# A change to a kernel

A Trainium2 kernel in Tile. Each change is traced through the code before it is run; then its result is given, and at the end why.

## The inputs

From the reference program:

~~~python
D_MODEL = 2048
BATCH = 1
SEQ = 256
DEPTH = 1
GRID_W = 64
CTX_LEN = 256
EPS = 1e-6
ATT_HEADS = 16
ATT_KV_HEADS = 4
ATT_GROUP = ATT_HEADS // ATT_KV_HEADS
ATT_HEAD_DIM = 128
ATT_WIDTH = ATT_HEADS * ATT_HEAD_DIM
ATT_KV_WIDTH = ATT_KV_HEADS * ATT_HEAD_DIM
WINDOW = 128
Q_BLOCK = 128
ROPE_BASE = 10000.0
HG_HEADS = 16
HG_EXPAND = 128
HG_HEAD_V = 128
HG_FDIM = HG_HEADS * HG_EXPAND
HG_VDIM = HG_HEADS * HG_HEAD_V
CHUNK = 64
LB_REST_INIT = 1.5
N_BRANCH = 2
OFF_ATT_Q = 0
OFF_ATT_K = OFF_ATT_Q + ATT_WIDTH
OFF_ATT_V = OFF_ATT_K + ATT_KV_WIDTH
OFF_ATT_G = OFF_ATT_V + ATT_KV_WIDTH
OFF_HG_Q = OFF_ATT_G + ATT_WIDTH
OFF_HG_FF = OFF_HG_Q + HG_FDIM
OFF_HG_FB = OFF_HG_FF + HG_FDIM
OFF_HG_I = OFF_HG_FB + HG_FDIM
OFF_HG_G = OFF_HG_I + HG_VDIM
OFF_MERGE = OFF_HG_G + HG_VDIM
IN_COLS = OFF_MERGE + N_BRANCH * D_MODEL
kernel_name = 'hybrid_hgrn2_swa_sink_block'
_drawn_inputs = setup_inputs
def setup_inputs(seed: int = 0) -> dict:
    key = jax.random.key(seed)
    ks = jax.random.split(key, 17)
    f32 = jnp.float32
    nrm = lambda k, shape: jax.random.normal(k, shape, dtype=f32)
    return {
        'x': nrm(ks[0], (BATCH, SEQ, D_MODEL)),
        'c': nrm(ks[1], (BATCH, D_MODEL)),
        'ctx': nrm(ks[2], (BATCH, CTX_LEN, D_MODEL)),
        'c_ctx': nrm(ks[3], (D_MODEL,)),
        'w_ada': nrm(ks[4], (DEPTH, D_MODEL, 3 * D_MODEL)) * (0.5 * D_MODEL ** -0.5),
        'b_ada': nrm(ks[5], (DEPTH, 3 * D_MODEL)) * 0.02,
        'norm_gain': 1.0 + 0.02 * nrm(ks[6], (DEPTH, D_MODEL)),
        'w_in': nrm(ks[7], (DEPTH, D_MODEL, IN_COLS)) * D_MODEL ** -0.5,
        'b_merge': nrm(ks[8], (DEPTH, N_BRANCH, D_MODEL)) * 0.02,
        'lb_logits_fwd': (0.1 * nrm(ks[9], (DEPTH + 1, HG_FDIM))).at[-1].add(LB_REST_INIT),
        'lb_logits_bwd': (0.1 * nrm(ks[10], (DEPTH + 1, HG_FDIM))).at[-1].add(LB_REST_INIT),
        'hgrn_norm_gain': 1.0 + 0.02 * nrm(ks[11], (DEPTH, HG_VDIM)),
        'w_o_hgrn': nrm(ks[12], (DEPTH, HG_VDIM, D_MODEL)) * HG_VDIM ** -0.5,
        'sink_logits': nrm(ks[13], (DEPTH, ATT_HEADS)) * 0.5,
        'w_o_attn': nrm(ks[14], (DEPTH, ATT_WIDTH, D_MODEL)) * ATT_WIDTH ** -0.5,
        'w_out': nrm(ks[15], (DEPTH, D_MODEL, D_MODEL)) * D_MODEL ** -0.5,
        'final_norm_gain': 1.0 + 0.02 * nrm(ks[16], (D_MODEL,)),
    }
def setup_inputs(seed=0):
    import zlib
    import numpy as np
    out = dict(_drawn_inputs(seed))
    spreads = {}
    factors = {'ctx': 6.502,
     'c_ctx': 3.121,
     'b_ada': 5.965,
     'norm_gain': 8.0,
     'b_merge': 21.596,
     'lb_logits_fwd': 2.936,
     'lb_logits_bwd': 2.984,
     'hgrn_norm_gain': 39.943,
     'sink_logits': 8.0,
     'final_norm_gain': 8.418}
    for name, (base, spread) in spreads.items():
        noise = np.random.default_rng([zlib.crc32(name.encode()), seed]).standard_normal(out[name].shape)
        drawn = base * np.exp(spread * noise) if base else spread * noise
        out[name] = jnp.asarray(drawn.astype(out[name].dtype))
    for name, factor in factors.items():
        out[name] = (out[name] * factor).astype(out[name].dtype)
    return out
~~~

## The kernel

This version passes the check below. Parts that the changes do not touch are left out, as marked.

~~~python
from contextlib import ExitStack
import concourse.bass as bass
import concourse.tile as tile
from concourse import mybir
from concourse._compat import with_exitstack
F32 = mybir.dt.float32
F32R = mybir.dt.float32r
U8 = mybir.dt.uint8
AF = mybir.ActivationFunctionType
ALU = mybir.AluOpType
PSUM = bass.MemoryType.PSUM
P = 128
D = 2048
T = 256
KT = D // P
HD = 128
EPS = 1e-6
NEG = -3.0e38
PRIO = 100000
C_Q, C_K, C_V, C_G = 0, 2048, 2560, 3072
C_HQ, C_FF, C_FB, C_HI, C_HG = 5120, 7168, 9216, 11264, 13312
C_MA, C_MB = 15360, 17408
K_ID = 0
K_COS = 128
K_SIN = K_COS + 2 * HD
K_TRI = K_SIN + 2 * HD
K_END = K_TRI + 2 * P
LEVELS = (1, 2, 4, 8, 16)
@with_exitstack
def block_kernel(ctx: ExitStack, tc: tile.TileContext, x, c, cx, c_ctx, w_ada, b_ada, norm_gain, w_in,
# ... lines 31 to 33 left out
    def pl(name, bufs=1, **kw):
        return tc.tile_pool(name=name, bufs=bufs, **kw)
    few = ctx.enter_context(pl("few", side="right"))
    fp = ctx.enter_context(pl("fp", side="right"))
    pad = ctx.enter_context(pl("pad"))
    base = ctx.enter_context(pl("base"))
    wp = ctx.enter_context(pl("wp"))
    pj = ctx.enter_context(pl("pj", 4, space=PSUM))
    ps = ctx.enter_context(pl("ps", 1, space=PSUM))
    dram = ctx.enter_context(pl("dram", space=bass.MemoryType.DRAM))
    def row_bcast(src, n):
        return bass.AP(src.tensor, src.offset, [[0, P], [1, n]])
    def wload(w, row0, nk, col0, ncol, rp=None):
        raw = (rp or wp).tile([P, 1024], F32, tag="raw", name="raw", bufs=8 if rp else 5)
        rv = raw[:, : len(col0) * nk * ncol].rearrange("p (g k c) -> p g k c", g=len(col0), k=nk)
        for g, co in enumerate(col0):
            nc.sync.dma_start(rv[:, g], w[row0: row0 + nk * P, co: co + ncol].rearrange("(k p) c -> p k c", p=P))
        return raw, rv
    last_lo = [None]
    def wchunk(w, row0, nk, col0, ncol):
        cl = col0 if isinstance(col0, tuple) else (col0,)
        raw, rv = wload(w, row0, nk, cl, ncol)
        h = wp.tile([P, 1024], F32R, tag="wh", name="wh", bufs=3)
        lo = wp.tile([P, 1024], F32R, tag="wl", name="wl", bufs=3)
        n = len(cl) * nk * ncol
        with tc.high_priority(PRIO):
            act.activation(h[:, :n], raw[:, :n], AF.Copy)
            last_lo[0] = dve.tensor_tensor(lo[:, :n], raw[:, :n], h[:, :n].bitcast(F32), op=ALU.subtract).ins
        parts = [(h[:, g * nk * ncol: (g + 1) * nk * ncol].rearrange("p (k c) -> p k c", k=nk),
                  lo[:, g * nk * ncol: (g + 1) * nk * ncol].rearrange("p (k c) -> p k c", k=nk)) for g in range(len(cl))]
        return parts if isinstance(col0, tuple) else parts[0]
    def mm3(o, s, m, first, last):
        pe.matmul(o, s[0], m[0], start=first, stop=False)
        pe.matmul(o, s[0], m[1], start=False, stop=False)
        pe.matmul(o, s[1], m[0], start=False, stop=last)
    def mm_high_first(parts):
        for o, s, m, first, _ in parts:
            pe.matmul(o, s[0], m[0], start=first, stop=False)
            pe.matmul(o, s[1], m[0], start=False, stop=False)
        for o, s, m, _, last in parts:
            pe.matmul(o, s[0], m[1], start=False, stop=last)
    def bank(name="pj"):
        return pj.tile([P, 512], F32, tag="pj", name=name)
    def proj_tok_g(w, col0, src, toks):
        banks = [bank() for _ in toks]
        for k0 in range(0, KT, 2):
            h, lo = wchunk(w, k0 * P, 2, col0, 512)
            mm_high_first([(banks[i], src(k0 + j, t), (h[:, j, :], lo[:, j, :]), k0 + j == 0, k0 + j == KT - 1)
                           for j in range(2) for i, t in enumerate(toks)])
            yield len(toks) * 6 * 512
        return banks
    def result(g):
        while True:
            try:
                next(g)
            except StopIteration as e:
                return e.value
    def proj_tok(*a):
        return result(proj_tok_g(*a))
    def proj_col_chunk(banks, ch, k0, ntok, nk=4, j0=0):
        h, lo = ch
        for i in range(2):
            cs = slice(i * P, (i + 1) * P)
            for j in range(j0, j0 + nk):
                kt = k0 + j
                mm3(banks[i][:, :ntok], (h[:, j, cs], lo[:, j, cs]), (xH[:, kt, :ntok], xL[:, kt, :ntok]),
                    kt == 0, kt == KT - 1)
    def proj_col_g(w, col0):
        banks = [bank() for _ in range(2)]
        for k0 in range(0, KT, 4):
            proj_col_chunk(banks, wchunk(w, k0 * P, 4, col0, 256), k0, 512)
            yield 24 * 512
        return banks
    def proj_col_x_g(w, col0):
        banks = [bank() for _ in range(2)]
        for k0 in range(0, KT, 4):
            h, lo = wchunk(w, k0 * P, 4, col0, 256)
            parts = [(banks[i], slice(i * P, (i + 1) * P), j) for j in range(4) for i in range(2)]
            for o, cs_, j in parts:
                pe.matmul(o.rearrange("p (a t) -> p a t", a=2), h[:, j, cs_], xHL[:, :, k0 + j, :T],
                          start=k0 + j == 0, stop=False)
            for o, cs_, j in parts:
                pe.matmul(o[:, :T], lo[:, j, cs_], xH[:, k0 + j, :T], start=False, stop=k0 + j == KT - 1)
            yield 24 * T
        return banks
    def halves_sum(bank_, tag, bufs):
        o = base.tile([P, 512], F32, tag=tag, name="hsum", bufs=bufs)
        act.activation(o[:, :T], bank_[:, T:], AF.Copy)
        dve.tensor_tensor(o[:, :T], bank_[:, :T], o[:, :T], op=ALU.add)
        return o[:, :T]
    cs = few.tile([P, K_END], F32, name="cs")
    ident = cs[:, K_ID: K_ID + P]
    mk = pad.tile([P, len(LEVELS), 32], U8, name="mk")
    crow = pad.tile([48, P], F32, name="crow")
    pad.tile([P, 88], F32, name="space0")
    mhalf = pad.tile([P, 8], F32, name="mhalf")
    pool.memset(mhalf, -0.5)
    xHL = base.tile([P, 2, KT, 512], F32R, tag="xHL", name="xHL")
    xH, xL = xHL[:, 0], xHL[:, 1]
    cols = pad.tile([P, P], F32, name="cols")
    lbc = pad.tile([P, 4, 16], F32, name="lbc")
    turn = [0]
    def alt():
        turn[0] ^= 1
        return f"al{turn[0] + 1}"
    def rstd_of(ss, n, rs):
        w = ss.shape[1]
        pool.tensor_scalar(rs, ss, 1.0 / n, EPS, op0=ALU.mult, op1=ALU.add)
        pool.tensor_tensor(rs, rs, mhalf[:, :w], op=ALU.pow)
    def x_st(kt, t):
        sl = slice(t * P, (t + 1) * P)
        return xH[:, kt, sl], xL[:, kt, sl]
    def gate_chunk(acc, g, k0):
        cc = cg[:, k0: k0 + 1]
        if k0 == 0:
            dve.tensor_scalar(acc, wg, cc, None, op0=ALU.mult)
        else:
            dve.scalar_tensor_tensor(acc, wg, cc, acc, op0=ALU.mult, op1=ALU.add)
    def gate_end(acc, g):
        tq = ps.tile([P, 512], F32, tag="o" if g == 2 else "tp", name="tqg")
        for q in range(4):
            pe.transpose(tq[:, q * P: (q + 1) * P], acc[:, q * P: (q + 1) * P], ident)
        red = pad.tile([P, 4], F32, tag="redg", name="redg")
        dve.tensor_reduce(red, tq.rearrange("p (q k) -> p q k", q=4), mybir.AxisListType.X, ALU.add)
        gv = gcol[:, 4 * g: 4 * g + 4]
        dve.tensor_tensor(gv, red, gv, op=ALU.add)
    def forget(banks, d, h0, F):
        for i in range(2):
            sg = base.tile([P, 512], F32, tag="sm", name="sg", bufs=3)
            act.activation(sg, banks[i], AF.Sigmoid)
            dve.tensor_scalar(F[:, i, :], sg, lbc[:, 2 + d, h0 + i: h0 + i + 1],
                              lbc[:, d, h0 + i: h0 + i + 1], op0=ALU.mult, op1=ALU.add)
    cg = pad.tile([P, KT], F32, name="cg")
    gcol = few.tile([P, KT], F32, name="gcol")
    few.tile([P, 16], F32, name="space1")
    gate_rows = dram.tile([KT, P], F32, name="gate_rows")
    F_dr = [[dram.tile([P, 1024], F32, name=f"F{d}_{n}") for n in range(8)] for d in range(2)]
    v_dr = [[dram.tile([P, 1024], F32, name=f"v{g}_{t}") for t in range(2)] for g in range(4)]
    hg_dr = [dram.tile([P, 1024], F32, name=f"hg{g}") for g in range(4)]
    ma_dr = [dram.tile([P, 1024], F32, name=f"ma{n}") for n in range(4)]
    mb_dr = [dram.tile([P, 1024], F32, name=f"mb{n}") for n in range(4)]
    kv_dr = [[dram.tile([P, 1024], F32, name=f"kv{i}_{t}") for t in range(2)] for i in range(2)]
    qr_dr = [dram.tile([P, 1024], F32, name=f"qr{j}") for j in range(4)]
    q_dr = [[dram.tile([P, 1024], F32, name=f"q{j}_{z}") for z in range(2)] for j in range(4)]
    ag_dr = [dram.tile([P, 1024], F32, name=f"ag{j}") for j in range(4)]
    FIRST = (("F0", 2), ("F1", 1), ("F0", 2))
    with pl("st", reuse_waits="tile") as st:
        acc0 = fp.tile([P, 2, 512], F32, tag="acc", name="acc0")
        cT = acc0[:, 1, :].rearrange("p (k r) -> p k r", r=32)
        mod = st.tile([P, 2, KT, 2], F32, name="mod")
        rows = st.tile([48, P], F32, name="rows")
        rows2 = st.tile([80, P], F32, name="rows2")
        csig = st.tile([32, P], F32, name="csig")
        ssx = st.tile([P, 4], F32, name="ssx")
        ssy = st.tile([P, 4, 4], F32, name="ssy")
        rsx = st.tile([P, 4], F32, name="rsx")
        st.tile([P, 32], F32, name="space")
        X = st.tile([P, 4, D], F32, name="X")
        rv = lambda a: a.rearrange("(r p) -> r p", p=P)
        with tc.high_priority(3 * PRIO):
# ... lines 194 to 201 left out
            tp = ps.tile([P, 512], F32, tag="tp", name="tp")
# ... lines 203 to 209 left out
        tp = ps.tile([P, 512], F32, tag="tp", name="tp")
# ... lines 211 to 213 left out
        dgx = base.tile([P, 512], F32, tag="bb", name="dgx", bufs=2)
        ones = base.tile([P, 512], F32, tag="bb", name="onesx", bufs=2)[:, :P]
        pool.memset(ones, 1.0)
        rsb = acc0[:, 0, :]
        def turn_x(i):
            for n in range(4):
                junk = base.tile([P, 512], F32, tag="sm", name="junk", bufs=3)
# ... lines 221 to 239 left out
        def spread_rs():
            pr_ = ps.tile([P, 512], F32, tag="al2", name="prs")
            pe.matmul(pr_, ones, dgx, start=True, stop=True)
            with tc.high_priority(2 * PRIO):
                act.activation(rsb, pr_, AF.Copy)
        def modulation(k, n):
            w = n * P
            pa = ps.tile([P, 512], F32, tag="al1", name="pa")
            for k0 in range(0, KT, 4):
                rv_ = st.tile([P, 2, 4, 256], F32, tag="raw", name="raw", bufs=4)[:, :, :, :w]
# ... lines 250 to 256 left out
            part = base.tile([P, 512], F32, tag="bb", name="part", bufs=2)
# ... lines 258 to 263 left out
            tq = ps.tile([P, 512], F32, tag="tp", name="tq")
            for q in range(2 * n):
                pe.transpose(tq[:, q * P: (q + 1) * P], part[:, q * P: (q + 1) * P], ident)
            red = st.tile([P, 4, 2], F32, tag="red", name="red", bufs=2)
# ... lines 268 to 275 left out
        def halves(t):
            return [t[:, i * T: (i + 1) * T].rearrange("p (a t) -> p a t", a=2) for i in range(2)]
        rsh = halves(rsb)
        def modulate(kt, between=None, behind=None):
            xm = base.tile([P, 512], F32, tag="sm", name="xm", bufs=3)
# ... lines 281 to 296 left out
        def bounds():
            tb = ps.tile([P, 512], F32, tag="tp", name="tp")
# ... lines 299 to 301 left out
            lm = st.tile([P, 2, 16], F32, name="lm")
            le = st.tile([P, 2, 2, 16], F32, name="le")
# ... lines 304 to 311 left out
        def first_loads(u, k, n):
            raws[u] = [wload(w_in, k * P, n, (co,), nc_)[0][:, : n * nc_] for co, nc_ in ((C_FF, 512), (C_FB, 256))]
        def first_highs(u, n):
            tg, nb = FIRST[u % 3]
            f = [wp.tile([P, 1024], F32R, tag=tg_, name=tg_, bufs=3)[:, : n * 512] for tg_ in ("wh", "wl")]
            qt = fp.tile([P, 2, 512], F32R, tag=tg, name="wq", bufs=nb)
            q = [qt[:, r, : n * 256] for r in range(2)]
            for hl, raw in zip((f, q), raws[u]):
                act.activation(hl[0], raw, AF.Copy)
            fv = [a.rearrange("p (k c) -> p k c", k=n) for a in f]
            chunks[u] = [[a[:, :, :256] for a in fv], [a.rearrange("p (k c) -> p k c", k=n) for a in q],
                         [a[:, :, 256:] for a in fv]]
            return [lambda hl=hl, raw=raw: dve.tensor_tensor(hl[1], raw, hl[0].bitcast(F32), op=ALU.subtract)
                    for hl, raw in zip((f, q), raws[u])]
# ... lines 326 to 334 left out
                def with_low(b):
                    for o, hw, lw in parts[b]:
                        pe.matmul(o, hw, xL[:, kt, :], start=False, stop=last)
# ... lines 338 to 353 left out
        def take(g, n):
            for _ in range(n):
                next(g, None)
        def rest(n):
            idle = ps.tile([P, 512], F32, tag="tp", name="idle")
            for q in range(n):
                pe.transpose(idle[:, (q % 4) * P: (q % 4 + 1) * P], ident, ident)
        UNITS = [(k, 2) for k in range(0, KT, 2)]
# ... lines 362 to 368 left out
        with tc.manual_schedule(engines={mybir.EngineType.PE, mybir.EngineType.SP, mybir.EngineType.Activation,
# ... lines 370 to 381 left out
            first = [(bank(), bank()), (bank(), bank()),
                     tuple(ps.tile([P, 512], F32, tag=tg, name="pf") for tg in ("o", "al2"))]
            plan = {0: 2, 2: 3, 3: 9}
            for u, (k, n) in enumerate(UNITS):
# ... lines 386 to 394 left out
                for i, _ in enumerate(first_pieces(first, u, k, n)):
                    take(after, plan.get(i, 0))
                    if i == 3 and u + 1 < len(UNITS):
                        first_loads(u + 1, *UNITS[u + 1])
        with tc.manual_schedule(engines={mybir.EngineType.PE, mybir.EngineType.SP}):
            for b, (d, h0) in enumerate(((0, 0), (1, 0), (0, 2))):
                tg, nb = FIRST[b]
                ff = fp.tile([P, 2, 512], F32, tag=tg, name="ff", bufs=nb)
# ... lines 403 to 406 left out
        mkf = wp.tile([P, 1024], F32, tag="raw", name="mkf", bufs=5)[:, : 32 * len(LEVELS)]
# ... lines 408 to 410 left out
    def bank8():
        i = turn8[0] % 8
        turn8[0] += 1
        return bank() if i < 4 else ps.tile([P, 512], F32, tag=("tp", "o", "al1", "al2")[i - 4], name="pm")
    def half(a, h):
        return a.rearrange("p (a h t) -> p a h t", a=2, h=2)[:, :, h, :]
    def pairs_of(a):
        return a.rearrange("p (a t) -> p a t", a=2)
    def run(g):
        for _ in g:
            pass
    def output_gate(g):
        bg = yield from proj_tok_g(w_in, C_HG + 512 * g, x_st, range(2))
        for t in range(2):
            sg = base.tile([P, 512], F32, tag="sm", name="sgg", bufs=3)
            act.activation(sg, bg[t], AF.Sigmoid)
            dve.tensor_tensor(sg, bg[t], sg, op=ALU.mult)
            nc.gpsimd.dma_start(hg_dr[g][:, t * 512: (t + 1) * 512], sg)
    def gates():
        def fetch(g, k0):
            nc.gpsimd.dma_start(wg, w_ada[k0 * P: (k0 + 1) * P, 4096 + 512 * g: 4608 + 512 * g])
        fetch(0, 0)
        yield
        for g in range(4):
            for k0 in range(KT):
                gate_chunk(accT[:, 0, :], g, k0)
                if (g, k0) != (3, KT - 1):
                    fetch(g + (k0 + 1) // KT, (k0 + 1) % KT)
                yield
            gate_end(accT[:, 0, :], g)
        yield
        tg = ps.tile([P, 512], F32, tag="tp", name="tgr")
        pe.transpose(tg[:KT, :P], gcol, ident)
        grow_ = base.tile([P, 512], F32, tag="sm", name="grow", bufs=3)
        act.activation(grow_[:KT, :P], tg[:KT, :P], AF.Copy)
        nc.gpsimd.dma_start(gate_rows, grow_[:KT, :P])
    with pl("sp", reuse_waits="tile") as sp:
        S = sp.tile([P, 2, 4, 8, T], F32R, name="S")
        t_at = [0]
        def tmp():
            t_at[0] ^= 1
            return sp.tile([P, 1024], F32, tag="T", name="T") if t_at[0] else \
                fp.tile([P, 1024], F32, tag="acc", name="T")
        def token_sums(g):
            def a(h, kh):
                return [X[:, 8 * kh + 4 * g: 8 * kh + 4 * g + 4, :].rearrange("p k (a h t) -> p k a h t", a=2, h=2)
                        [:, :, :, h, :].bitcast(F32) for X in (xH, xL)]
            def v(t):
                return t.rearrange("p (k a t) -> p k a t", k=4, a=2)
            def put(i, t):
                ks = slice(4 * g, 4 * g + 4)
                dst = [S[:, z, i, ks, :].rearrange("p k t -> p (k t)") for z in range(2)]
                act.activation(dst[0], t, AF.Copy)
                dve.tensor_tensor(dst[1], t, dst[0].bitcast(F32), op=ALU.subtract)
            def step(out, x_, y_, op):
                dve.tensor_tensor(out, x_, y_, op=op)
# ... lines 467 to 479 left out
        def sums(i):
            return lambda k: S[:, :, i, k, :].rearrange("p z (a t) -> p z a t", a=2)
        def sides(h, kh):
            return lambda k: xHL[:, :, 8 * kh + k, :].rearrange("p z (a h t) -> p z a h t", a=2, h=2)[:, :, :, h, :]
        ORDER = ((0, "b11", sides(0, 0)), (1, "t1", sums(0)), (2, "t2", sums(1)), (3, "b22", sums(3)),
                 (4, "t3", sums(2)), (5, "b21", sides(0, 1)), (6, "t4", sides(1, 1)))
        def combos(b):
            def sub(o, x_, y_):
                with tc.high_priority(PRIO):
                    dve.tensor_tensor(o, x_, y_, op=ALU.subtract)
# ... lines 490 to 501 left out
        def two(src):
            h = wp.tile([P, 1024], F32R, tag="wh", name="wh", bufs=3)
            lo = wp.tile([P, 1024], F32R, tag="wl", name="wl", bufs=3)
            with tc.high_priority(PRIO):
                act.activation(h, src, AF.Copy)
                dve.tensor_tensor(lo, src, h.bitcast(F32), op=ALU.subtract)
            return h, lo
        def quad_col(d, h0):
# ... lines 510 to 514 left out
            sg = [base.tile([P, 512], F32, tag="sm", name="sg", bufs=3) for _ in range(2)]
            s15 = fp.tile([P, 2, 512], F32, tag="F1", name="s15")
            su = None
            def joined(m, s, dst):
                dve.tensor_tensor(s, m, s, op=ALU.add)
                dve.tensor_tensor(dst, pairs_of(s[:, :T]), pairs_of(s[:, T:]), op=ALU.add)
            for (i, _, mv), src in zip(ORDER, combos(b)):
# ... lines 522 to 529 left out
                with tc.high_priority(2 * PRIO):
                    if i < 2:
                        act.activation(s15[:, i, :], m_[i], AF.Copy)
                    elif i == 2:
                        su = base.tile([P, 512], F32, tag="bb", name="su", bufs=2)
# ... lines 535 to 544 left out
            F = fp.tile([P, 2, 512], F32, tag="F0", name="F0", bufs=2)
# ... lines 546 to 550 left out
        def quad_tok(col0, dst):
            m_ = [None] * 7
            out = [fp.tile([P, 2, 512], F32, tag="F0", name="vo", bufs=2) for _ in range(2)]
            sn = {}
            def add(o, x_, y_):
                dve.tensor_tensor(o, x_, y_, op=ALU.add)
            def done_with(i):
                def place(t, c):
                    return out[t][:, :, c * T: (c + 1) * T]
                with tc.high_priority(2 * PRIO):
                    if i < 2:
                        sn[i] = base.tile([P, 512], F32, tag="sm", name="sn", bufs=3)
                        act.activation(sn[i], m_[i], AF.Copy)
                    elif i == 2:
                        sn[2] = base.tile([P, 512], F32, tag="bb", name="sn", bufs=2)
                        add(sn[2], m_[2], sn[0])
                    elif i == 3:
                        sn[3] = base.tile([P, 512], F32, tag="bb", name="sn", bufs=2)
                        add(sn[3], sn[2], sn[1])
                        add(place(0, 1), pairs_of(m_[3]), pairs_of(sn[3]))
                    elif i == 4:
                        add(sn[2], m_[4], sn[2])
                        add(place(1, 1), pairs_of(sn[2]), pairs_of(sn[1]))
                    elif i == 5:
                        add(place(0, 0), pairs_of(m_[5]), pairs_of(sn[0]))
                    else:
                        add(place(1, 0), pairs_of(m_[6]), pairs_of(sn[2]))
            for s in range(2):
                b = {n: wload(w_in, 1024 * (n[0] == "2") + 512 * s, 4, (col0 + T * (n[1] == "2"),), T)[0]
                     for n in ("11", "12", "22", "21")}
                for (i, _, st_), src in zip(ORDER, combos(b)):
                    h, lo = [a.rearrange("p (k c) -> p k c", k=4) for a in two(src)]
                    if s == 0:
                        m_[i] = bank8()
                    st4 = [(k, z) for k in range(4) for z in range(2)]
                    for k, z in st4:
                        o = m_[i][:, z * T: (z + 1) * T]
                        sh, sl = [st_(4 * s + k)[:, a, z, :] for a in range(2)]
                        pe.matmul(o, sh, h[:, k, :], start=s == 0 and k == 0 and z == 0, stop=False,
                                  skip_group_check=True)
                        pe.matmul(o, sl, h[:, k, :], start=False, stop=False, skip_group_check=True)
                    for k, z in st4:
                        o = m_[i][:, z * T: (z + 1) * T]
                        pe.matmul(o, st_(4 * s + k)[:, 0, z, :], lo[:, k, :], start=False,
                                  stop=s == 1 and k == 3 and z == 1, skip_group_check=True)
                    if s == 1:
                        done_with(i)
            for t in range(2):
                nc.gpsimd.dma_start(dst[t], out[t].rearrange("p a c -> p (a c)"))
        with tc.manual_schedule(engines={mybir.EngineType.PE}):
            bv0 = proj_tok(w_in, C_HI, x_st, range(4))
            for g in range(2):
                token_sums(g)
            for t in range(2):
                vo = fp.tile([P, 2, 512], F32, tag="F0", name="vo", bufs=2)
                with tc.high_priority(2 * PRIO):
                    act.activation(vo[:, 0, :], bv0[t], AF.Copy)
                    dve.tensor_copy(vo[:, 1, :], bv0[2 + t])
                nc.gpsimd.dma_start(v_dr[0][t], vo.rearrange("p a c -> p (a c)"))
            run(output_gate(0))
            for g in range(1, 4):
# ... lines 612 to 618 left out
    def bias_row(row, n, late=None):
        bb = base.tile([P, 512], F32, tag="bb", name="bb", bufs=2)
        if late is not None:
            pool.tensor_copy(bb[:, 0:1], late)
        nc.gpsimd.dma_start(bb, row_bcast(b_merge[row: row + 1, n * 512: (n + 1) * 512], 512))
        return bb
    hp = ctx.enter_context(pl("hg", reuse_waits="tile"))
    bH = hp.tile([P, KT, T], F32R, name="bH")
    bL = hp.tile([P, KT, T], F32R, name="bL")
    zero = few.tile([P, 1], F32, name="zero")
    pool.memset(zero, 0.0)
    zeros = zero.to_broadcast([P, T])
    def ctx_decay(F, ds):
        rev = lambda a: bass.AP(a.tensor, a.offset + T - 2, [list(a.ap[0]), [-1, T - 1]])
        for d in ds:
            e = base.tile([P, 512], F32, tag="sm", name="e", bufs=3).rearrange("p (h t) -> p h t", h=2)
            for i in range(2):
                if d == 0:
                    pool.memset(e[:, i, T - 1: T], 1.0)
                    dve.tensor_tensor_scan(rev(e[:, i, 0: T - 1]), rev(F[0][:, i, T + 1: 512]), zeros[:, : T - 1], 1.0,
                                           ALU.mult, ALU.add)
                else:
                    pool.memset(e[:, i, 0:1], 1.0)
                    dve.tensor_tensor_scan(e[:, i, 1:T], F[1][:, i, T: 511], zeros[:, : T - 1], 1.0, ALU.mult, ALU.add)
            dve.scalar_tensor_tensor(F[d][:, :, T:], F[d][:, :, T:], -1.0, e, op0=ALU.add, op1=ALU.mult)
    def pair(g, p, F, banks_q):
        h0 = 4 * g + 2 * p
        v, vc = vv[:, 0], vv[:, 1]
        A = hp.tile([P, 4, 512], F32, tag="A", name="A")
        X2 = hp.tile([P, 2048], F32, tag="X2", name="X2")
        E = [F[d][:, :, T:] for d in range(2)]
        qk = hp.tile([P, 2, 512], F32, tag="qk", name="qk")
        qT, ksum = qk[:, 0, :], qk[:, 1, :]
        Kmt = hp.tile([P, 2, 512], F32, tag="Km", name="Kmt")
        def v3(ap):
            return ap.rearrange("p (h t) -> p h t", h=2)
# ... lines 655 to 666 left out
        def mix(a0, da, t0, nt, b):
            return bass.AP(Af.tensor, Af.offset + a0 * 512 + t0,
                           [pst, [2 * b, nt // (2 * b)], [da * 512 + b, 2], [1, b]])
# ... lines 670 to 672 left out
        def copies(b):
            for slots, a in ((kslot, 0), (qslot, 1)):
                if b in slots:
                    dst, src = slots[b], mix(a, 3 - 2 * a, 0, 512, b)
                    if len(dst.shape) == 3:
                        for h in range(2):
                            act.activation(dst[:, h].rearrange("p (n two b) -> p n two b", two=2, b=b),
                                           mix(a, 3 - 2 * a, h * T, T, b), AF.Copy)
                    else:
                        act.activation(dst.rearrange("p (n two b) -> p n two b", two=2, b=b), src, AF.Copy)
        def cut(slot, t0, n):
            return slot[:, t0 // T, t0 % T: t0 % T + n] if len(slot.shape) == 3 else slot[:, t0: t0 + n]
        def level(al, c0, b):
            n = 64 if b == 64 else 32
            for a in range(4):
                for g in range(4):
# ... lines 689 to 699 left out
                    pe.matmul(o, ky, mv, start=True, stop=True, tile_position=(0, 32 * g))
        def keep(al, c0, b):
            if b == 64:
                for c in range(2):
# ... lines 704 to 713 left out
        def spread():
            for g in range(4):
                rows = slice(32 * g, 32 * g + 32)
                for z in range(2):
                    c0 = 32 * (g ^ z)
                    act.activation(AT[rows, 0:4, c0: c0 + 32], near[rows, :, 32 * z: 32 * z + 32], AF.Copy)
# ... lines 720 to 742 left out
        AT = X2[:, :512].rearrange("p (a t) -> p a t", a=4)
        near = X2[:, 512:768].rearrange("p (a b) -> p a b", a=4)
        TT = X2[:, 1024:]
        def al_bank():
            return ps.tile([P, 512], F32, tag=alt(), name="al")
        wT = X2[:, 1024:].rearrange("p (a s) -> p a s", a=8)
        for d in range(2):
            tw = ps.tile([P, 512], F32, tag=alt(), name="tw")
# ... lines 751 to 760 left out
        so = hp.tile([P, 2, 512], F32, tag="so", name="so")
        qslot[64] = so[:, 1]
        S = so[:, 0, :].rearrange("p (d h v) -> p d h v", d=2, h=2)
        sb = ps.tile([P, 512], F32, tag="o", name="sb")
# ... lines 765 to 787 left out
        for al, c0, b in ((a3, 0, 8), (a3, P, 16), (a3, 2 * P, 32), (a4, 0, 64)):
            level(al, c0, b)
        kt = ps.tile([P, 512], F32, tag="o", name="kt")
# ... lines 791 to 794 left out
        KT = Kmt[:, 0, :]
        act.activation(KT, kt, AF.Copy)
        for al, c0, b in ((a3, 0, 8), (a3, P, 16), (a3, 2 * P, 32), (a4, 0, 64)):
# ... lines 798 to 813 left out
        ob = ps.tile([P, 2, 2, HD], F32, tag="o", name="ob")
# ... lines 815 to 823 left out
        srs = few.tile([P, 8], F32, tag="ss", name="ss", bufs=2)
# ... lines 825 to 835 left out
        def turned():
            to = ps.tile([P, 2, 2, HD], F32, tag="tp", name="to")
            for i in range(2):
                for t in range(2):
                    pe.transpose(to[:, i, t, :], ot[:, t, i, :], ident)
            for i in range(2):
                h = h0 + i
                gc = cols[:, 112 + h: 113 + h]
                tv = to[:, i].rearrange("p t v -> p (t v)")
                act.activation(bH[:, h, :], tv, AF.Copy, scale=gc)
                dve.scalar_tensor_tensor(bL[:, h, :], tv, gc, bH[:, h, :].bitcast(F32), op0=ALU.mult, op1=ALU.subtract)
        done[:] = [turned]
    done = []
    STEP = 24 * 512
# ... lines 850 to 864 left out
    def load_values(g, p):
        cl = slice(p * T, (p + 1) * T)
        for z in (1, 0):
            for t in range(2):
                nc.gpsimd.dma_start(vv[:, z, t, :], v_dr[g][t].rearrange("p (a c) -> p a c", a=2)[:, z, cl])
        nc.gpsimd.dma_start(hg, hg_dr[g].rearrange("p (t c) -> p t c", t=2)[:, :, cl])
    def merge_out(row, n):
        bb = bias_row(row, n)
        bm = yield from proj_tok_g(w_in, (C_MA, C_MB)[row] + n * 512, x_st, range(2))
        for t in range(2):
            sg = base.tile([P, 512], F32, tag="sm", name="sgm", bufs=3)
            dve.tensor_tensor(sg, bm[t], bb, op=ALU.add)
            act.activation(sg, sg, AF.Sigmoid)
            nc.scalar.dma_start((ma_dr, mb_dr)[row][n][:, t * 512: (t + 1) * 512], sg)
    def rope(dst, src, t):
        cos = cs[:, K_COS + t * HD: K_COS + (t + 1) * HD].unsqueeze(1).unsqueeze(1).to_broadcast([P, 2, 2, HD])
        dve.tensor_tensor(dst, src.rearrange("p (r h d) -> p r h d", r=2, h=2), cos, op=ALU.mult)
        tmp = base.tile([P, 4, 2, 2, 32], F32, tag="bb", name="rt", bufs=2)
        sv = src.rearrange("p (h a s d) -> p h a s d", h=4, a=2, s=2)
        sn = cs[:, K_SIN + t * HD: K_SIN + (t + 1) * HD].rearrange("p (a s d) -> p a s d", a=2, s=2)
        for s in range(2):
            dve.tensor_tensor(tmp[:, :, :, s, :], sv[:, :, :, 1 - s, :],
                              sn[:, :, s, :].unsqueeze(1).to_broadcast([P, 4, 2, 32]), op=ALU.mult)
        tf = tmp.rearrange("p (r h) a s d -> p r h (a s d)", r=2)
        dve.tensor_tensor(dst, dst, tf, op=ALU.add)
    XH, XL = xH[:, :, T:], xL[:, :, T:]
    def split(dh, dl, src, **kw):
        act.activation(dh, src, AF.Copy, **kw)
        dve.tensor_tensor(dl, src, dh.bitcast(F32), op=ALU.subtract)
    tasks, task = [], [None]
    def tasks_on():
        if task[0]:
            task[0]()
        task[0] = tasks.pop(0)() if tasks else None
    def turn_tile(src, dst, scale=1.0):
        tk = ps.tile([P, 512], F32, tag="tp", name="tkt")
        for j in range(4):
            pe.transpose(tk[:, j * P: (j + 1) * P], src[:, j * HD: (j + 1) * HD], ident)
        tk = tk.rearrange("p (r c) -> p r c", r=dst[0].shape[1])
        act.activation(dst[0], tk, AF.Copy, scale=scale)
        dve.scalar_tensor_tensor(dst[1], tk, scale, dst[0].bitcast(F32), op0=ALU.mult, op1=ALU.subtract)
    def attn_keys(z, t):
        def fetch():
            kr = base.tile([P, 512], F32, tag="sm", name="kr", bufs=3)
            nc.gpsimd.dma_start(kr, kv_dr[0][t][:, z * 512: (z + 1) * 512])
            if z == 0:
                kx, kr = kr, base.tile([P, 512], F32, tag="sm", name="kx", bufs=3)
                rope(kr.rearrange("p (r h d) -> p r h d", r=2, h=2), kx, t)
            return lambda: turn_tile(kr, [X[:, z: 8: 2, t * P: (t + 1) * P] for X in (XH, XL)])
        return fetch
    def attn_values():
        for t in range(4):
            vr = base.tile([P, 512], F32, tag="sm", name="vr", bufs=3)
            nc.gpsimd.dma_start(vr, kv_dr[1][t % 2][:, (t // 2) * 512: (t // 2 + 1) * 512])
            rows = slice(8 + 2 * t, 10 + 2 * t)
            split(XH[:, rows, :], XL[:, rows, :], vr.rearrange("p (r c) -> p r c", r=2))
            yield
    def attn_queries(j):
        def fetch(t):
            qr = base.tile([P, 512], F32, tag="sm", name="qr", bufs=3)
            nc.gpsimd.dma_start(qr, qr_dr[j][:, t * 512: (t + 1) * 512])
            def then():
                q = [XL[:, 8 + 4 * z + 2 * t: 10 + 4 * z + 2 * t, :] for z in range(2)]
                turn_tile(qr, q, HD ** -0.5)
                for z in range(2):
                    nc.gpsimd.dma_start(q_dr[j][z][:, t * 512: (t + 1) * 512].rearrange("p (r c) -> p r c", r=2),
                                        q[z].bitcast(F32))
            return then
        bq = yield from proj_tok_g(w_in, C_Q + 512 * j, x_st, range(2))
        for t in range(2):
            qr = base.tile([P, 512], F32, tag="sm", name="qr", bufs=3)
            rope(qr.rearrange("p (r h d) -> p r h d", r=2, h=2), bq[t], t)
            nc.gpsimd.dma_start(qr_dr[j][:, t * 512: (t + 1) * 512], qr)
            tasks.append(lambda t=t: fetch(t))
    def attn_gates(j):
        for hf in range(2):
            bg = yield from proj_col_x_g(w_in, C_G + 512 * j + 256 * hf)
            for i, b in enumerate(bg):
                gs = halves_sum(b, "bb", 2)
                sg = base.tile([P, 512], F32, tag="sm", name="sga", bufs=3)[:, :T]
                act.activation(sg, gs, AF.Sigmoid)
                dve.tensor_tensor(sg, sg, gs, op=ALU.mult)
                c0 = (2 * hf + i) * T
                nc.gpsimd.dma_start(ag_dr[j][:, c0: c0 + T], sg)
    def load_forgets(n):
        F = [None, None]
        for d in range(2):
            F[d] = fp.tile([P, 2, 512], F32, tag=f"F{d}", name=f"F{d}", bufs=2 - d)
            nc.gpsimd.dma_start(F[d].rearrange("p i t -> p (i t)"), F_dr[d][n])
            yield
        for d in range(2):
            ctx_decay(F, (d,))
            yield
        return F
    def side_work():
        values = attn_values()
        tasks.extend(attn_keys(z, t) for z in range(2) for t in range(2))
        blocks = (output_gate(1), merge_out(0, 0), output_gate(2), attn_queries(0), merge_out(0, 1), output_gate(3),
                  attn_queries(1), merge_out(0, 2), attn_gates(0), merge_out(0, 3), attn_queries(2), merge_out(1, 0),
                  attn_gates(1), merge_out(1, 1), attn_queries(3), merge_out(1, 2), attn_gates(2), merge_out(1, 3),
                  attn_gates(3))
        for n, g in enumerate(blocks):
            for k, got in enumerate(g):
                yield got
                if n > 16 and k % 2:
                    next(values, None)
            yield 0
    side = side_work()
    SIDE = (20, 20, 20, 20, 20, 20, 20, 31)
    def inputs(n, res):
        units, F, at = 0, None, [2.5, 5, 6.5, 8]
        steps = load_forgets(n + 1) if n < 7 else iter(())
        for i in range(SIDE[n]):
            if i in (7, 10, 13, 16):
                tasks_on()
            got = next(side, None)
            if got is None:
                break
            units += got
            if at and units >= at[0] * STEP:
                at.pop(0)
                next(steps, None)
            yield got
        if n < 7:
            F = result(steps)
            res[:] = [F, (yield from proj_col_x_g(w_in, C_HQ + 2 * (n + 1) * HD))]
        else:
            run(side)
    def with_gates(filler):
        for got in filler:
            count[0] += got
            if count[0] >= 1.25 * STEP:
                count[0] -= 1.25 * STEP
                with tc.issue_after(last_lo[0]):
                    next(gate, None)
            yield got
    y = [None] * 4
    with tc.manual_schedule(engines={mybir.EngineType.PE}):
        accT = fp.tile([P, 2, 512], F32, tag="acc", name="acc")
        gate, count = gates(), [0]
        vv = hp.tile([P, 2, 2, T], F32, tag="v", name="v")
        hgw = hp.tile([P, 2, 512], F32, tag="gate", name="hgw")
# ... lines 1007 to 1017 left out
    def b_st(kt, t):
        sl = slice(t * P, (t + 1) * P)
        return bH[:, kt, sl], bL[:, kt, sl]
    merged = []
    def part_a(n):
        by = yield from proj_tok_g(w_oh, n * 512, b_st, range(2))
        merged.extend((n, t, by[t]) for t in range(2))
    run(gate)
    def k_mov(j):
        return XH[:, 2 * j: 2 * j + 2, :], XL[:, 2 * j: 2 * j + 2, :]
    def v_st(kt, j):
        r, co = 8 + 2 * kt + j // 2, (j % 2) * HD
        return XH[:, r, co: co + HD], XL[:, r, co: co + HD]
    sgb = {}
    Q_TAGS = (("v", "qk"), ("gate", "so"))
    G_TAGS = ((hp, "Km"), (fp, "acc"))
    def gt_tile(j, shape, name):
        po, tg = G_TAGS[j % 2]
        return po.tile(shape, F32, tag=tg, name=name)
    at = hp
    with tc.manual_schedule(engines={mybir.EngineType.PE}):
        sk = few.tile([P, 16], F32, name="sk")
        pool.tensor_copy(sk[:, 0:1], gcol[:, 0:1])
        nc.gpsimd.dma_start(sk, row_bcast(sink, 16))
        def load_queries(j, st):
            st["q"] = [at.tile([P, 2, 4, P], F32R, tag=tg, name="qTa") for tg in Q_TAGS[j % 2]]
            for z in range(2):
                nc.gpsimd.dma_start(st["q"][z].rearrange("p a h t -> p (a h t)"), q_dr[j][z])
        def load_gates(j, st):
            st["g"] = gt_tile(j, [P, 4, T], "ga")
            nc.gpsimd.dma_start(st["g"].rearrange("p h t -> p (h t)"), ag_dr[j])
        def attend(sts):
            prs, pTs = {}, {}
            def scores(n):
                j, t, i = n // 8, n // 4 % 2, n % 4
                h = 4 * j + i
                sc = ps.tile([P, 512], F32, tag=alt(), name="sc")
# ... lines 1055 to 1057 left out
                mx = few.tile([P, 4], F32, tag="mx", name="mx", bufs=4)
# ... lines 1059 to 1062 left out
                pr = base.tile([P, 512], F32, tag=tg, name="pr", bufs=nb)
# ... lines 1064 to 1069 left out
            def turned(n):
                i = n % 4
                if i == 0:
                    pTs[n // 4] = [at.tile([P, 4, 4, P], F32R, tag=tg, name="pT") for tg in ("A", "X2")]
                pT = pTs[n // 4]
                tk = ps.tile([P, 4, P], F32, tag="tp", name="tkp")
                for q in range(4):
                    pe.transpose(tk[:, q, :], prs[n][:, q * P: (q + 1) * P], ident)
                split(pT[0][:, :, i, :], pT[1][:, :, i, :], tk)
            def values(m):
                j, t = m // 2, m % 2
                pT = pTs[m]
                ob = ps.tile([P, 512], F32, tag="o", name="oba")
                for kt in range(4):
                    mm3(ob, v_st(kt, j), [X[:, kt].rearrange("p h t -> p (h t)") for X in pT], kt == 0, kt == 3)
                br = base.tile([P, 4, P], F32, tag="bb", name="br", bufs=2)
                dve.tensor_tensor(br, ob.rearrange("p (h t) -> p h t", h=4), sts[j]["g"][:, :, t * P: (t + 1) * P],
                                  op=ALU.mult)
                hs = slice(4 * j, 4 * j + 4)
                split(xH[:, hs, t * P: (t + 1) * P], xL[:, hs, t * P: (t + 1) * P], br)
# ... lines 1090 to 1106 left out
        def fill():
            for n in range(4):
                for k, _ in enumerate(part_a(n)):
                    yield
                    if merged and k in (1, 3):
                        merge()
            while merged:
                merge()
                yield
        def merge():
            n, t, b = merged.pop(0)
            with tc.issue_after(last_lo[0]):
                dve.tensor_tensor(y[n][:, t, :], b, y[n][:, t, :], op=ALU.mult)
# ... lines 1120 to 1123 left out
        def load_y(n):
            y[n] = hp.tile([P, 2, 512], F32, tag="qk", name="y") if n == 3 else \
                fp.tile([P, 2, 512], F32, tag="F0" if n < 2 else "F1", name="y", bufs=2 if n < 2 else 1)
            nc.gpsimd.dma_start(y[n].rearrange("p t c -> p (t c)"), ma_dr[n])
# ... lines 1128 to 1134 left out
    xv = [at.tile([P, D], F32, tag=tg, name="xv") for tg in ("A", "X2")]
    fg = [at.tile([P, 1024], F32, tag="v", name="fg"), None]
    gt = [at.tile([P, 1024], F32, tag=tg, name="gt") for tg in Q_TAGS[1]]
# ... lines 1138 to 1142 left out
    def part_b(n):
        by = proj_tok(w_oa, n * 512, x_st, range(2))
        for t in range(2):
            yt = base.tile([P, 512], F32, tag="sm", name="yt", bufs=3)
            dve.tensor_tensor(yt, by[t], sgb[n][:, t, :], op=ALU.mult)
            dve.tensor_tensor(y[n][:, t, :], y[n][:, t, :], yt, op=ALU.add)
        tks = [ps.tile([P, 4, P], F32, tag=tg, name="tky") for tg in ("tp", "o")]
# ... lines 1150 to 1156 left out
    def load_merge(n):
        sgb[n] = gt_tile(n, [P, 2, 512], "sgb")
        nc.gpsimd.dma_start(sgb[n].rearrange("p t c -> p (t c)"), mb_dr[n])
# ... lines 1160 to 1164 left out
    def y_st(kt, t):
        sl = slice(t * P, (t + 1) * P)
        return XH[:, kt, sl], XL[:, kt, sl]
    fin = few.tile([P, 16], F32, name="fin")
    ssf = fin[:, :10].rearrange("p (t n) -> p t n", t=2)
    rsf = fin[:, 10:12]
    def settle(t, bo, c0, width, slot):
        cl = slice(c0, c0 + width)
        ch = slice(c0 % 1024, c0 % 1024 + width)
        ht = base.tile([P, 512], F32, tag="bb", name="ht", bufs=2)[:, :width]
        dve.tensor_tensor(ht, bo, gt[c0 // 1024][:, ch], op=ALU.mult)
        dve.tensor_tensor(xv[t][:, cl], xv[t][:, cl], ht, op=ALU.add)
        sq = base.tile([P, 512], F32, tag="sm", name="fsq", bufs=3)[:, :width]
        act.activation(sq, xv[t][:, cl], AF.Square, accum_out=ssf[:, t, slot: slot + 1])
        dve.tensor_tensor(xv[t][:, cl], xv[t][:, cl], fg[c0 // 1024][:, ch], op=ALU.mult)
    lw = [fp.tile([P, 4, 256], F32, tag=tg, name="lw", bufs=nb) for tg, nb in FIRST] + \
        [fp.tile([P, 4, 256], F32, tag="acc", name="lw")]
    fg[1] = at.tile([P, 1024], F32, tag="qk", name="fg")
# ... lines 1183 to 1186 left out
    def last_weights(i):
        ks = slice(4 * i, 4 * i + 4)
        dve.tensor_tensor(lw[i], lw[i], gt[1][:, 768:].unsqueeze(1).to_broadcast([P, 4, 256]), op=ALU.mult)
        split(bH[:, ks, :], bL[:, ks, :], lw[i])
# ... lines 1191 to 1211 left out
    for t in range(2):
# ... lines 1213 to 1216 left out
        with tc.high_priority(PRIO):
# ... lines 1218 to 1220 left out
            sq = base.tile([P, 512], F32, tag="sm", name="fsq", bufs=3)[:, :256]
# ... lines 1222 to 1224 left out
        for c0, c1, on_act in ((0, 512, True), (512, 1024, False), (1024, 1536, True), (1536, D, False)):
# ... lines 1226 to 1255 left out
def kernel(**inputs):
# ... lines 1257 to 1261 left out
    ins = {
        "x": a["x"][0], "c": a["c"], "ctx": a["ctx"][0], "c_ctx": a["c_ctx"], "w_ada": a["w_ada"][0],
        "b_ada": a["b_ada"][0], "norm_gain": a["norm_gain"][0], "w_in": a["w_in"][0], "b_merge": a["b_merge"][0],
        "lb_logits_fwd": a["lb_logits_fwd"], "lb_logits_bwd": a["lb_logits_bwd"],
        "hgrn_norm_gain": a["hgrn_norm_gain"][0], "w_o_hgrn": a["w_o_hgrn"][0], "sink_logits": a["sink_logits"],
        "w_o_attn": a["w_o_attn"][0], "w_out": a["w_out"][0], "final_norm_gain": a["final_norm_gain"],
# ... lines 1268 to 1271 left out
    for name, v in ins.items():
        v = np.ascontiguousarray(v)
        arrays[f"in_{name}_dram"] = v
        args.append(nc.dram_tensor(f"in_{name}_dram", v.shape, mybir.dt.from_np(v.dtype), kind="ExternalInput").ap())
    args.append(nc.dram_tensor("out_0_dram", (T, D), F32, kind="ExternalOutput").ap())
# ... lines 1277 to 1281 left out
~~~

## The check

Each version is built for the chip and then run in the instruction-level simulator with its race detector on. The run must end, and the outputs must be finite and agree with the reference within bounds. A version can fail by a data race, a semaphore race, a deadlock, NaN or inf, wrong values, a read of memory that it has not written, or a refusal by the build. The simulator fills memory that was never written with NaN and refuses most reads of bytes that still belong to an earlier tile. Tile gives a tile its slot at its first write; tiles of one tag take their slots in the order in which the code first writes them, while other ready work may be reordered; a deadlock over slots is found when the kernel is built. The race detector takes semaphore waits and drains, with what follows from them, as order. Queue order serves between TensorE's matmuls and transposes, except in the row-tile case below; on another engine it does not order a compute instruction's write after an earlier compute instruction's read, whatever the distance. It also counts as data races, when nothing orders them, two engines on one PSUM bank and 32-partition quadrant, reads included; two matmuls from different row tiles of one tiling mode into one bank and quadrant; and two Pool instructions in which different Q7 cores both read or both write the same 16 partitions, the cores being counted from each operand's start partition. A wait on an engine's compute instruction covers its earlier compute instructions. Most reads of SBUF or PSUM bytes last written under another tensor's name are refused, padding included.

## Change 1, to the kernel above

~~~diff
--- before.py
+++ after.py
@@ -49,7 +49,12 @@
         for g, co in enumerate(col0):
             nc.sync.dma_start(rv[:, g], w[row0: row0 + nk * P, co: co + ncol].rearrange("(k p) c -> p k c", p=P))
         return raw, rv
-    last_lo = [None]
+    last_hi, last_lo = [None], [None]
+    def behind_chunk():
+        both = ExitStack()
+        both.enter_context(tc.issue_after(last_hi[0]))
+        both.enter_context(tc.issue_after(last_lo[0]))
+        return both
     def wchunk(w, row0, nk, col0, ncol):
         cl = col0 if isinstance(col0, tuple) else (col0,)
         raw, rv = wload(w, row0, nk, cl, ncol)
@@ -57,7 +62,7 @@
         lo = wp.tile([P, 1024], F32R, tag="wl", name="wl", bufs=3)
         n = len(cl) * nk * ncol
         with tc.high_priority(PRIO):
-            act.activation(h[:, :n], raw[:, :n], AF.Copy)
+            last_hi[0] = act.activation(h[:, :n], raw[:, :n], AF.Copy).ins
             last_lo[0] = dve.tensor_tensor(lo[:, :n], raw[:, :n], h[:, :n].bitcast(F32), op=ALU.subtract).ins
         parts = [(h[:, g * nk * ncol: (g + 1) * nk * ncol].rearrange("p (k c) -> p k c", k=nk),
                   lo[:, g * nk * ncol: (g + 1) * nk * ncol].rearrange("p (k c) -> p k c", k=nk)) for g in range(len(cl))]
@@ -419,13 +424,19 @@
     def run(g):
         for _ in g:
             pass
+    outs, tasks, task = [], [], [None]
+    def send():
+        while outs:
+            o = outs.pop(0)
+            nc.scalar.dma_start(*o[:2])
+            tasks.extend(o[2:])
     def output_gate(g):
         bg = yield from proj_tok_g(w_in, C_HG + 512 * g, x_st, range(2))
         for t in range(2):
             sg = base.tile([P, 512], F32, tag="sm", name="sgg", bufs=3)
             act.activation(sg, bg[t], AF.Sigmoid)
             dve.tensor_tensor(sg, bg[t], sg, op=ALU.mult)
-            nc.gpsimd.dma_start(hg_dr[g][:, t * 512: (t + 1) * 512], sg)
+            outs.append((hg_dr[g][:, t * 512: (t + 1) * 512], sg))
     def gates():
         def fetch(g, k0):
             nc.gpsimd.dma_start(wg, w_ada[k0 * P: (k0 + 1) * P, 4096 + 512 * g: 4608 + 512 * g])
@@ -608,6 +619,7 @@
                     dve.tensor_copy(vo[:, 1, :], bv0[2 + t])
                 nc.gpsimd.dma_start(v_dr[0][t], vo.rearrange("p a c -> p (a c)"))
             run(output_gate(0))
+            send()
             for g in range(1, 4):
                 quad_tok(C_HI + 512 * g, v_dr[g])
             for i, co in enumerate((C_K, C_V)):
@@ -891,11 +903,8 @@
     def split(dh, dl, src, **kw):
         act.activation(dh, src, AF.Copy, **kw)
         dve.tensor_tensor(dl, src, dh.bitcast(F32), op=ALU.subtract)
-    tasks, task = [], [None]
     def tasks_on():
-        if task[0]:
-            task[0]()
-        task[0] = tasks.pop(0)() if tasks else None
+        task[0] = (task[0]() if task[0] else None) or (tasks.pop(0)() if tasks else None)
     def turn_tile(src, dst, scale=1.0):
         tk = ps.tile([P, 512], F32, tag="tp", name="tkt")
         for j in range(4):
@@ -907,17 +916,24 @@
         def fetch():
             kr = base.tile([P, 512], F32, tag="sm", name="kr", bufs=3)
             nc.gpsimd.dma_start(kr, kv_dr[0][t][:, z * 512: (z + 1) * 512])
-            if z == 0:
-                kx, kr = kr, base.tile([P, 512], F32, tag="sm", name="kx", bufs=3)
-                rope(kr.rearrange("p (r h d) -> p r h d", r=2, h=2), kx, t)
-            return lambda: turn_tile(kr, [X[:, z: 8: 2, t * P: (t + 1) * P] for X in (XH, XL)])
+            dst = [X[:, z: 8: 2, t * P: (t + 1) * P] for X in (XH, XL)]
+            if z:
+                return lambda: turn_tile(kr, dst)
+            def rotate():
+                kx = base.tile([P, 512], F32, tag="sm", name="kx", bufs=3)
+                with behind_chunk():
+                    rope(kx.rearrange("p (r h d) -> p r h d", r=2, h=2), kr, t)
+                return lambda: turn_tile(kx, dst)
+            return rotate
         return fetch
     def attn_values():
         for t in range(4):
             vr = base.tile([P, 512], F32, tag="sm", name="vr", bufs=3)
             nc.gpsimd.dma_start(vr, kv_dr[1][t % 2][:, (t // 2) * 512: (t // 2 + 1) * 512])
+            yield
             rows = slice(8 + 2 * t, 10 + 2 * t)
-            split(XH[:, rows, :], XL[:, rows, :], vr.rearrange("p (r c) -> p r c", r=2))
+            with behind_chunk():
+                split(XH[:, rows, :], XL[:, rows, :], vr.rearrange("p (r c) -> p r c", r=2))
             yield
     def attn_queries(j):
         def fetch(t):
@@ -934,18 +950,23 @@
         for t in range(2):
             qr = base.tile([P, 512], F32, tag="sm", name="qr", bufs=3)
             rope(qr.rearrange("p (r h d) -> p r h d", r=2, h=2), bq[t], t)
-            nc.gpsimd.dma_start(qr_dr[j][:, t * 512: (t + 1) * 512], qr)
-            tasks.append(lambda t=t: fetch(t))
+            outs.append((qr_dr[j][:, t * 512: (t + 1) * 512], qr, lambda t=t: fetch(t)))
     def attn_gates(j):
         for hf in range(2):
-            bg = yield from proj_col_x_g(w_in, C_G + 512 * j + 256 * hf)
+            cols_ = proj_col_x_g(w_in, C_G + 512 * j + 256 * hf)
+            for k in range(4):
+                yield next(cols_)
+                if k == 0 and outs:
+                    with behind_chunk():
+                        send()
+            bg = result(cols_)
             for i, b in enumerate(bg):
                 gs = halves_sum(b, "bb", 2)
                 sg = base.tile([P, 512], F32, tag="sm", name="sga", bufs=3)[:, :T]
                 act.activation(sg, gs, AF.Sigmoid)
                 dve.tensor_tensor(sg, sg, gs, op=ALU.mult)
                 c0 = (2 * hf + i) * T
-                nc.gpsimd.dma_start(ag_dr[j][:, c0: c0 + T], sg)
+                outs.append((ag_dr[j][:, c0: c0 + T], sg))
     def load_forgets(n):
         F = [None, None]
         for d in range(2):
@@ -953,11 +974,12 @@
             nc.gpsimd.dma_start(F[d].rearrange("p i t -> p (i t)"), F_dr[d][n])
             yield
         for d in range(2):
-            ctx_decay(F, (d,))
+            with behind_chunk() if last_lo[0] else ExitStack():
+                ctx_decay(F, (d,))
             yield
         return F
     def side_work():
-        values = attn_values()
+        values, NB = attn_values(), 19
         tasks.extend(attn_keys(z, t) for z in range(2) for t in range(2))
         blocks = (output_gate(1), merge_out(0, 0), output_gate(2), attn_queries(0), merge_out(0, 1), output_gate(3),
                   attn_queries(1), merge_out(0, 2), attn_gates(0), merge_out(0, 3), attn_queries(2), merge_out(1, 0),
@@ -966,9 +988,13 @@
         for n, g in enumerate(blocks):
             for k, got in enumerate(g):
                 yield got
-                if n > 16 and k % 2:
+                if outs and k == 0:
+                    with behind_chunk():
+                        send()
+                if n > NB - 3:
                     next(values, None)
             yield 0
+        send()
     side = side_work()
     SIDE = (20, 20, 20, 20, 20, 20, 20, 31)
     def inputs(n, res):
~~~

### Trace

1. The diff in order.
 - `last_hi` and `behind_chunk()`: same-engine issue edges only, no buffer.
 - `wchunk`: keeps the `.ins` of the ACT copy.
 - `outs`, `tasks`, `task`, `send()`: a list of pending stores, issued by `nc.scalar.dma_start`; `tasks` moves up.
 - `output_gate`: its store goes to `outs`, so tag "sm" (3 slots) is held longer; `send()` follows `run(output_gate(0))`.
 - `tasks_on`: a task may return a further stage.
 - `attn_keys`: the rope becomes its own stage; `kx` (tag "sm") is first written there.
 - `attn_values`: one more `yield` per tile, with the split behind the chunk.
 - `attn_queries`, `attn_gates`: stores go to `outs`; `attn_gates` steps its projection by hand.
 - `load_forgets`: `ctx_decay` behind the chunk.
 - `side_work`: `NB = 19`, sends after k == 0, values stepped at every k, a last `send()`.

2. Are the new edges well formed? `last_lo[0]` already takes `.ins` from a builder, and `last_hi[0]` takes the same from `act.activation`. Each names an instruction traced earlier, so an edge points backward in code. `send` puts DMAs on ACT, the engine of `last_hi`; `rope` is DVE, the engine of `last_lo`; `split` has one of each. The Pool memsets in `ctx_decay` get no edge. `behind_chunk` enters both contexts and returns an `ExitStack`, which the `with` closes. The first use comes after `proj_tok(w_in, C_HI, ...)` has set both names.

3. Is the new DMA legal? It is an fp32 SBUF tile to an fp32 DRAM tile with no cast, accumulate or transpose, issued from ACT. The Trainium skill's DMA page gives plain copies to the SP and ACT queues, and `merge_out` already issues such stores from ACT. The operands are the former ones.

4. Does the yield count still meet `SIDE`? `proj_tok_g` yields 2048/128/2 = 8. `attn_gates` yields 4 per half, 8 in all; after the fourth `next(cols_)`, `result(cols_)` resumes past the last yield and receives the banks. Each block adds `yield 0`, so 19 × 9 = 171, and `SIDE` sums to 7·20 + 31 = 171. Block b owns pulls 9b to 9b+8, its tail running in pull 9b+8.

5. When are stores sent? A tail in pull 9b+8 fills `outs`; `send` runs on resuming after k == 0 of the next block, in pull 9b+10. For `attn_gates` half 0, the tail is in pull 9b+4 and the send in 9b+5. Query blocks are 3, 6, 10 and 14, so their tasks appear in pulls 37, 64, 100 and 136. `send` issues the store to `qr_dr` before appending the fetch, so Tile sees a write followed by a read.

6. Do the tasks still finish? Calls come before pulls 20n+7, +10, +13 and +16.
 - Keys: 7 fetch; 10 rotate; 13 turn and fetch; 16 rotate; 27 turn and fetch z=1; 30 turn and fetch; 33 turn. `turn_tile` returns None, so the `or` pops the next task.
 - Block 3's queries: 47, 50, 53. Block 6's: 67, 70, 73. Block 10's: 107, 110, 113.
 - Block 14's: the call at 136 comes before pull 136 appends them, so they run at 147, 150 and 153.
 All 12 tasks end by the call before pull 153.

7. Could a query turn overwrite attention values? Both use `XL` rows 8 to 15. Values begin when `n > NB - 3`, that is n = 17, whose first pull is 153. The first `next(values)` runs in pull 154 and loads; the first split comes in pull 155. The last query turn is traced at 153, with its DMA out of `XL`, so the splits follow it in code and Tile makes them wait for that DMA. This margin is narrow but holds.

8. Are all values written? Eight resumptions are needed, load and split for four tiles. Block 17 gives eight, in pulls 154 to 161: load 0, split 0, ..., load 3, split 3. Block 18 has only spare ones.

9. Is every store made before it is read? `hg_dr[1]` is sent in pull 10, `hg_dr[2]` in 28 and `hg_dr[3]` in 55; the pairs for g = 1, 2, 3 start at pulls 20·2, 20·4 and 20·6, and even a load one pair early follows the send. For `ag_dr[3]`, half 1's tail is in pull 170, the last one of `range(31)`; the final `send()` is reached by `run(side)` in the else branch for n = 7. That branch runs if the filler is driven to its end; the driving lines (1007 to 1017) are left out. For n < 7 the same generator must be finished to fill `res`, and `run(side)` sits in that same place.

10. Can the three "sm" slots deadlock? The worst early order is `kr` (call 7), `sgg` t=0 and t=1 (pull 8), `kx` (call 10), then `send` (pull 10). `kx` needs a slot while `kr` waits for the rope that writes `kx`; only the `sgg` stores can free one, and they are later in code than the rope.

11. Does that send depend on `kx`? It needs the two finished `sgg` tiles and the issue of `last_hi`, the chunk traced in pull 9. That chunk takes `raw`, `wh` and `wl`, not "sm"; with `wh` at 3 slots it needs only matmuls three chunks back, which precede `kx` in PE order. `kx` meets PE at call 13, after the send. Here only PE is manually ordered, so the ACT DMA and the high-priority DVE conversion may run ahead of the blocked rope. The send frees two slots, `kx` takes one, and the rope frees `kr`. Closed.

12. Other crowded moments. At call 27, `sgg` ×2 are pending: `kx` of t=1 is turned and its slot becomes free for the new `kr`. In pull 112, `sga` ×2 join `qr` from call 110, which call 113 turns; half 0's send comes in pull 113. The `e` of `ctx_decay` may wait for such a send, but no send reads `e`. In pull 154 the send of block 16's stores precedes the `vr` load. Any "sm" tile inside `pair` lies in lines left out; the conversions a send waits for can still run up to three chunks ahead of PE.

13. Is any read unwritten, or any order lost? `rope` fully writes `kx` from `kr`, which the DMA filled under its own name; its destination and source are the former pair with the names swapped. `dst` is the former list. `ctx_decay` keeps its operands and only gains edges. A delayed store is still an accessor of its "sm" tile, so slot release waits for that DMA's completion. No PSUM access changes bank or engine.

14. Weighing: no certain fault was found. The riskiest new access is the fourth live "sm" tile `kx`, closed because `send()` depends only on work traced before `kx`; next is the `XL` scratch against the values, closed by `n > NB - 3`, which starts them at pull 154 after the turn at 153. The left-out driving loop leaves some doubt about the last `send()`. The forecast is a pass.

Verdict before the run: it passes the check (chance of passing: 84 in 100).

### Result

The version passed the check. It also gave the right result on a Trainium2 chip.

## Why change 1 passed

A near version produced NaN or inf:

~~~text
NonfiniteError: qr0_131 has 65536 nan elements, 100%
~~~

From that version to this one:

~~~diff
--- before.py
+++ after.py
@@ -425,8 +425,10 @@
         for _ in g:
             pass
-    outs = []
+    outs, tasks, task = [], [], [None]
     def send():
         while outs:
-            nc.scalar.dma_start(*outs.pop(0))
+            o = outs.pop(0)
+            nc.scalar.dma_start(*o[:2])
+            tasks.extend(o[2:])
     def output_gate(g):
         bg = yield from proj_tok_g(w_in, C_HG + 512 * g, x_st, range(2))
@@ -902,5 +904,4 @@
         act.activation(dh, src, AF.Copy, **kw)
         dve.tensor_tensor(dl, src, dh.bitcast(F32), op=ALU.subtract)
-    tasks, task = [], [None]
     def tasks_on():
         task[0] = (task[0]() if task[0] else None) or (tasks.pop(0)() if tasks else None)
@@ -950,6 +951,5 @@
             qr = base.tile([P, 512], F32, tag="sm", name="qr", bufs=3)
             rope(qr.rearrange("p (r h d) -> p r h d", r=2, h=2), bq[t], t)
-            outs.append((qr_dr[j][:, t * 512: (t + 1) * 512], qr))
-            tasks.append(lambda t=t: fetch(t))
+            outs.append((qr_dr[j][:, t * 512: (t + 1) * 512], qr, lambda t=t: fetch(t)))
     def attn_gates(j):
         for hf in range(2):
@@ -995,4 +995,5 @@
                     next(values, None)
             yield 0
+        send()
     side = side_work()
     SIDE = (20, 20, 20, 20, 20, 20, 20, 31)
~~~

The most fragile place is the round trip through `qr_dr`. Tile orders accesses as the code writes them, so the store must be traced before the fetch. `send()` issues `nc.scalar.dma_start(*o[:2])` and only then runs `tasks.extend(o[2:])`. That order is in the printed code.

In the near version `attn_queries` appended the task at once, while its store waited in `outs`. Block 3's tail runs in pull 35 and its send in pull 37. The key tasks end at call 33, so the call before pull 36 popped the query fetch and read half of `qr_dr[0]` before any store. The message, "qr0_131 has 65536 nan elements, 100%", fits 128 × 512, one such half; likely `qr0` is the DRAM tile named `f"qr{j}"`. Block 14 meets the same gap: tail 134, call 136, send later in pull 136.

Now call 36 finds no task, and the fetch waits until call 47. The near version also lacked the closing `send()`, so in the printed lines nothing stored the last half of `ag_dr[3]`, queued in pull 170; the message does not show that fault.

The trace in hindsight. The forecast was right. Step 5 decided it: the store is issued "before appending the fetch". Step 6 gave the timetable, including call 136, which comes before the tasks appear; step 9 found the need for the final `send()`. The closing step ranked `kx` riskiest, while the near run broke at the `qr_dr` order, which step 5 had closed. Steps 9 and 12 rested partly on left-out driving and `pair` lines; the pass settles the last `send()` in the simulator and the crowding of tag "sm" at the build, and the chip run gave the right result too.

To carry over. When a store to a scratch buffer is deferred into a list, check that the task reading that buffer back is queued only after the store is issued, by counting the calls between, and that the list is emptied after the last producer.
